# A change to a kernel

A Trainium2 kernel in raw Bass. Each change is traced through the code before it is run; then its result is given, and at the end why.

## The inputs

From the reference program:

~~~python
D_MODEL = 1024
BATCH = 1
SEQ = 256
DEPTH = 2
D_MIX = D_MODEL
HEAD_DIM = 64
RET_HEADS = 4
RET_WIDTH = RET_HEADS * HEAD_DIM
RET_CHUNK = 128
ROPE_BASE = 10000.0
NSA_HEADS = 8
NSA_KV_HEADS = 2
NSA_GROUP = NSA_HEADS // NSA_KV_HEADS
NSA_WIDTH = NSA_HEADS * HEAD_DIM
NSA_KV_WIDTH = NSA_KV_HEADS * HEAD_DIM
CMP_LEN = 32
CMP_STRIDE = 16
SEL_LEN = 64
N_SELECT = 16
WINDOW = 512
NSA_QBLOCK = 64
N_BRANCH = 3
FORCE_SCORE = 1.0e4
LRU_WIDTH = D_MIX - RET_WIDTH - NSA_WIDTH
LRU_BLOCKS = 4
LRU_BLOCK_DIM = LRU_WIDTH // LRU_BLOCKS
CONV_WIDTH = 4
LRU_C = 8.0
DEEPNORM_ALPHA = (2.0 * DEPTH) ** 0.25
DEEPNORM_BETA = (8.0 * DEPTH) ** -0.25
LN_EPS = 1e-5
IN_SIZES = (RET_WIDTH,) * 4 + (NSA_WIDTH,) + (NSA_KV_WIDTH,) * 6 + (NSA_WIDTH, NSA_HEADS * N_BRANCH, LRU_WIDTH, LRU_WIDTH)
D_IN = sum(IN_SIZES)
IN_SPLIT_POINTS = tuple(int(v) for v in np.cumsum(IN_SIZES)[:-1])
N_MIXERS = 2
DSW_GROUPS = ((128, 1), (512, 4), (2048, 16))
DSW_N_GROUPS = len(DSW_GROUPS)
def setup_inputs(seed=0):
    out = dict(first_inputs(seed))
    for name, value in second_inputs(seed + 1).items():
        if name != "x":
            out[name + "_2"] = value
    return out
def setup_inputs(seed=0):
    import zlib
    import numpy as np
    out = dict(_drawn_inputs(seed))
    spreads = {}
    factors = {'nsa_cmp_pos': 4.6,
     'lru_conv_b': 4.727,
     'lru_b_a': 8.0,
     'lru_b_x': 8.0,
     'norm_mix_2': 6.167,
     'norm_ffn_2': 3.516,
     'a_q_gain_2': 8.0,
     'a_k_gain_2': 8.0,
     'b_q_gain_2': 8.0,
     'b_k_gain_2': 8.0}
    for name, (base, spread) in spreads.items():
        noise = np.random.default_rng([zlib.crc32(name.encode()), seed]).standard_normal(out[name].shape)
        drawn = base * np.exp(spread * noise) if base else spread * noise
        out[name] = __import__('jax').numpy.asarray(drawn.astype(out[name].dtype))
    for name, factor in factors.items():
        out[name] = (out[name] * factor).astype(out[name].dtype)
    return out
~~~

## The kernel

This version passes the check below. Parts that the changes do not touch are left out, as marked.

~~~python
import math
from contextlib import ExitStack
import numpy as np
import concourse.bass as bass
from concourse import mybir
S = 256
TT = S // 128
D = 1024
KD = D // 128
HD = 64
LAYERS = 2
D_IN = 3352
# ... lines 13 to 15 left out
ALPHA = (2.0 * LAYERS) ** 0.25
# ... lines 17 to 55 left out
def build(nc, dram, out):
    F = mybir.dt.float32
    FR = mybir.dt.float32r
# ... lines 59 to 62 left out
    BLOCKS = []
    FIRST = {}
    def add_blocks(name, w, row0, rows, col_list, form, use):
        FIRST.setdefault(name, len(BLOCKS))
        for c0, n in col_list:
            BLOCKS.append(dict(w=w, row0=row0, kts=rows // 128, c0=c0, n=n, form=form, use=use,
                               first=True, last=True, act0=0, name=name))
    IN_COLS = [(COL["nq"], 512), (COL["nkc"], 512), (COL["nkw"], 512), (2560, COL["lx"] - 2560)]
    for l in range(LAYERS):
# ... lines 72 to 76 left out
    def add_ffn(l):
        add_blocks(f"up{l}", dram["ffn_w1_2"][l], 0, D, [(512 * i, 512) for i in range(8)], "feat", "relu2")
        FIRST[f"down{l}"] = len(BLOCKS)
        for c in range(2):
            for k in range(4):
                BLOCKS.append(dict(w=dram["ffn_w2_2"][l], row0=k * D, kts=8, c0=512 * c, n=512, form="tok",
# ... lines 83 to 91 left out
    NB = len(BLOCKS)
    CHUNKS = [(b, j) for b in range(NB) for j in range(BLOCKS[b]["kts"] // 4)]
    CHUNK0 = [sum(x["kts"] // 4 for x in BLOCKS[:b]) for b in range(NB + 1)]
    RAW = 3
    RING = 4
    PAIRED = [FIRST["out0"], FIRST["in1"], FIRST["out1"], FIRST["dsw"]]
# ... lines 98 to 103 left out
    def freed(b, half):
        before = sum(d["last"] for d in BLOCKS[:b])
        return before - bank(b, half) + half + 1 if paired(b) else before + 1
    def used(c):
        return sum(j < BLOCKS[b]["kts"] // 4 - 1 for b, j in CHUNKS[:c + 1])
# ... lines 109 to 111 left out
    ACT0 = [sum(ACTS[:i]) // 2 for i in range(11)]
    TRANS0 = [sum(n // 2 - c for n, c in zip(ACTS[:i], LRU_CHUNK)) for i in range(10)]
# ... lines 114 to 122 left out
    EMPTIED = {c: (empties(*c), 1 + sum(empties(*o) == empties(*c) for o in ORDER[:i])) for i, c in enumerate(ORDER)}
# ... lines 124 to 126 left out
    with ctx:
        def sb(name, shape, dt=F):
            return ctx.enter_context(nc.sbuf_tensor(name, shape, dt))
        def sem(name):
            return ctx.enter_context(nc.semaphore(name))
# ... lines 132 to 135 left out
        w_raw = sb("w_raw", [128, RAW, 4, 512])
        w_hi = sb("w_hi", [128, RING, 4, 512], FR)
        w_lo = sb("w_lo", [128, RING, 4, 512], FR)
# ... lines 139 to 150 left out
        conv_w = sb("conv_w", [128, LAYERS, 2, 4])
        lru_v = sb("lru_v", [128, LAYERS, 4, 2])
        lru_hb = sb("lru_hb", [128, LAYERS, 2, 2])
        lru_sp = sb("lru_sp", [128, LAYERS * 2])
        lam_exp = sb("lam_exp", [128, LAYERS * 2])
        lam_p = sb("lam_p", [128, 4, LAYERS * 2])
# ... lines 157 to 159 left out
        gate_w = sb("gate_w", [128, LAYERS, 2, 2, 128])
# ... lines 161 to 169 left out
        with nc.sbuf_tensor("area", [128, AREA], F) as area:
# ... lines 171 to 210 left out
        ln_f = cut(12288, 16, "p (v k) -> p v k", v=2)
        ln_fs = cut(12304, 16, "p (v k) -> p v k", v=2)
        qkv = cut(0, 9216, "p (t n) -> p t n", t=TT)
        sq = [cut(at, 1024, "p (t n) -> p t n", t=TT) for at in (9216, 13312)]
        stage = cut(10240, 3072, "p (s c n) -> p s c n", s=2, c=6)
        big_P = cut(13312, 2304, "p (s n) -> p s n", s=2)
        big_PT = cut(15616, 1536, "p (s n) -> p s n", s=4)
        bias_T = cut(17152, 1536, "p (s n) -> p s n", s=2)
        hot = cut(TT * 2840 + 4608, 1536, "p (k n) -> p k n", k=4)
        vec = cut(TT * 2840 + 6144, 1536, "p (k n) -> p k n", k=4)
        ps = [ctx.enter_context(nc.psum_tensor(f"ps{i}", [128, 512], F)) for i in (0, 1)]
        ps23 = ctx.enter_context(nc.psum_tensor("ps23", [128, 1024], F))
        ps4, ps5, ps6, ps7 = [ctx.enter_context(nc.psum_tensor(f"ps{i}", [128, 512], F)) for i in (4, 5, 6, 7)]
        tr_bank = [ps4, ps5]
        nsa_bank = [ps4, ps5, ps23[:, 0:512], ps23[:, 512:1024], ps6, ps7]
        act_bank = [ps4, ps5, ps23[:, 0:512], ps23[:, 512:1024]]
        bias_vec = nc.dram_tensor("bias_vec", [4, 16, 384], F, kind="Internal").ap()
# ... lines 228 to 233 stand in the diff
        consts_in = sem("consts_in")
        ident_in = sem("ident_in")
        x_in = [sem("x_in0"), sem("x_in1")]
        hot_in = sem("hot_in")
        gatew_zero = sem("gatew_zero")
        relb_in = sem("relb_in")
        relb_one = sem("relb_one")
        cw_in = sem("cw_in")
        ln_in = sem("ln_in")
        y_ready = sem("y_ready")
        ln_norm = sem("ln_norm")
        ln_fs_done = sem("ln_fs_done")
        scaled_done = sem("scaled_done")
        at_ps = sem("at_ps")
        at_hi = sem("at_hi")
        at_lo = sem("at_lo")
        vec_ps = sem("vec_ps")
# ... lines 251 to 303 left out
        dve_step = sem("dve_step")
# ... lines 305 to 309 left out
                 "up0": FFN0_U, "moba": MOBA_U, "mobao": MOBA_Y, "up1": FFN1_U}
        def y_bank(i):
            return (ps23[:, 0:512], ps23[:, 512:1024], ps4, ps5)[i]
        def bank_of(a, i):
            return y_bank(i) if a in (Y0, Y1, DSW_Y, MOBA_Y) else act_bank[i]
        def t_bank(ph, u, g):
            return (ps4, ps5, ps[0])[g] if ph == 2 else ps4 if ph < 2 else tr_bank[u % 2]
        def stage_plan(ph, p):
            first = p < 2
            b23 = (ps4, ps5) if first else (ps[0], ps[1])
            if ph == 3:
                return [(b23[c], [0], c) for c in range(2)]
            return [(tr_bank[c], [0, 1], c) for c in range(2)] + [(b23[c], [2], c) for c in range(2)]
        USED_BY = ["in0", "out0", "in1", "out1", "dsw", "dswo", "up0", "moba", "mobao", "up1"]
        last_block = {}
        for b, d in enumerate(BLOCKS):
            last_block[d["name"]] = b
        def blocks(name):
# ... lines 328 to 333 stand in the diff
        def tiles(b, half):
            return Y_ORDER if BLOCKS[b]["use"] == "deepnorm" and half == 0 else list(range(BLOCKS[b]["kts"]))
        def split_after(b, half):
            c = CHUNK0[b + 1] - 1 if half else CHUNK0[b]
            return [c + RING] if c + RING < len(CHUNKS) and (half or BLOCKS[b]["kts"] == 8) else []
        HIDDEN0 = {0: 0, 1: 16}
        AHEAD_A = [2, 1] + [2] * 12 + [0, 2]
        AHEAD_B = [3, 0] + [2] * 12 + [0, 2]
        block = ctx.enter_context(nc.Block())
        @block.sync
        def _(sp):
# ... lines 345 to 351 stand in the diff
            rows = out[0].rearrange("(t p) d -> p t d", p=128)
            for half in range(2):
                sp.wait_ge(acc_free[half], free_count(NB) - 1)
            sp.dma_start(rows[:, :, 0:512], x[:, :, 0:512]).then_inc(out_done, 16)
            for half in range(2):
                sp.wait_ge(acc_free[half], free_count(NB))
                sp.dma_start(rows[:, half, 512:1024], x[:, half, 512:1024]).then_inc(out_done, 16)
# ... lines 359 to 364 stand in the diff
                    pool.wait_ge(lru_y, l)
                    pool.wait_ge(ret_done, l)
                for v in range(2):
                    pool.dma_start(cw[:, v], dram["nsa_cmp_w"][l, v].rearrange("(m q) e -> q m e", q=128)).then_inc(cw_in, 16)
                for v in range(2):
                    for e in range(2):
                        pool.dma_start(cmp_pos[64 * e:64 * e + 64, v, :],
                                       dram["nsa_cmp_pos"][l, v].rearrange("(m e) d -> e d m", e=2)[e]).then_inc(cw_in, 16)
                if l == 0:
                    pool.wait_ge(vec_sb, 1)
                    pool.dma_start(bias_vec[0:3, 0:8].rearrange("k h m -> h k m"), vec[0:8, 0:3, :]).then_inc(vec_out, 16)
                    pool.dma_start(bias_vec[3, 0:16], vec[0:16, 3, :]).then_inc(vec_out, 16)
                b = FIRST[f"in{l}"] + 1
                for half in range(2):
                    pool.wait_ge(acc_free[half], free_count(b) + 1)
                pool.wait_ge(relb_one, 1)
                for v in range(2):
                    c0 = COL[("nkc", "nvc")[v]]
# ... lines 383 to 386 left out
                if l == 0:
                    for m in range(LAYERS):
# ... lines 389 to 392 left out
                    for m in range(LAYERS):
# ... lines 394 to 402 left out
            pool.wait_ge(w_hi_done, 2)
            with nc.allow_non_contiguous_dma(reason="vectors of one element per partition"):
                pool.dma_start(hot[0:33], dram["c_hot"]).then_inc(hot_in, 16)
                pool.dma_start(relb[0:32, :], dram["rel_bias_2"]).then_inc(relb_in, 16)
                for dst, src in ((rope, "c_rope"), (decay, "c_decay"),
                                 (causal, "c_causal"), (cmp_mask, "c_cmp_mask"), (cmp_any, "c_cmp_any"),
                                 (head_of, "c_head_of"), (half_of, "c_half_of"), (rep, "c_rep")):
                    n = len(dst.shape)
                    pool.dma_start(dst[tuple([slice(None)] * n)], dram[src]).then_inc(consts_in, 16)
                compression_operands(0)
                for i, nm in enumerate(("a_q_gain_2", "a_k_gain_2", "b_q_gain_2", "b_k_gain_2")):
                    for e in range(2):
                        pool.dma_start(qk_g[64 * e:64 * e + 64, i:i + 1], dram[nm][0].rearrange("(p o) -> p o", o=1)).then_inc(small_in, 16)
                for l in range(LAYERS):
                    pool.dma_start(norm_g[:, l], dram["norm_mix_2"][l].rearrange("(c p) -> p c", p=128)).then_inc(small_in, 16)
                    pool.dma_start(norm_g[:, 2 + l], dram["norm_ffn_2"][l].rearrange("(c p) -> p c", p=128)).then_inc(small_in, 16)
                for l in range(LAYERS):
                    if l:
                        compression_operands(l)
                    pool.wait_ge(y_ready, 2 * l + 2)
                    pool.wait_ge(lru_y, l + 1)
# ... lines 424 to 429 stand in the diff
                        pool.wait_ge(x_new, TT * LAYERS)
                        pool.wait_ge(vec_out, 32)
                    elif u == DSW_HEADS or u == DSW_HEADS + 1:
                        for half in range(2):
                            pool.wait_ge(acc_free[half], free_count(FIRST["moba"]))
                    else:
                        pool.wait_ge(ttr_done, g - 2 + 1)
                    if u < DSW_HEADS:
                        src = bass.AP(bias_vec.tensor, u * 384, [[1, 128], [16 * 384, 3], [1, S]])
                        dst = bias_T[:, u % 2, :].rearrange("p (g n) -> p g n", g=3)
                    else:
                        src = bass.AP(bias_vec.tensor, (3 * 16 + u - DSW_HEADS) * 384, [[1, 128], [1, S]])
                        dst = bias_T[:, u % 2, 0:S]
                    pool.dma_start(dst, src).then_inc(bias_in[u % 2], 16)
        SMALL = 16 * (8 + LAYERS * 2)
        @block.tensor
        def _(pe):
            def operand(b, half, k):
                name = BLOCKS[b]["name"]
                if name.startswith("down") and half == 0:
                    pe.wait_ge(hl_done, HIDDEN0[int(name[-1])] + (BLOCKS[b]["act0"] + k) // 2 + 1)
                elif name in ("in1", "dsw") and b == FIRST[name]:
                    pe.wait_ge(at_lo, ACT0[NEEDS[name]] + 2 * half + k // 4 + 1)
                elif name in ("out0", "out1") and b == FIRST[name] and half == 0:
                    pe.wait_ge(at_lo, ACT0[NEEDS[name]] + Y_ORDER.index(k) // 2 + 1)
                elif b == FIRST[name] and half == 0:
                    a = NEEDS[name]
                    pe.wait_ge(at_lo, min(ACT0[a] + LRU_CHUNK[a] + k // 2 + 1, ACT0[a + 1]))
            def token_steps(b, half, ks):
                d = BLOCKS[b]
                n = d["n"]
                hidden = d["name"].startswith("down")
                o = ps[bank(b, half)][:, 0:n]
                order = tiles(b, half)
                for k in ks:
                    c = CHUNK0[b] + k // 4
                    first, last = d["first"] and k == order[0], d["last"] and k == order[-1]
# ... lines 467 to 473 stand in the diff
                        ah = h_hi[:, d["act0"] + k, 128 * half:128 * half + 128]
                        al = h_lo[:, d["act0"] + k, 128 * half:128 * half + 128]
                    else:
                        ah = act_hi[:, k, 128 * half:128 * half + 128]
                        al = act_lo[:, k, 128 * half:128 * half + 128]
                    wh, wl = w_hi[:, c % RING, k % 4, 0:n], w_lo[:, c % RING, k % 4, 0:n]
                    pe.matmul(o, ah, wh, start=first, stop=False)
                    pe.matmul(o, ah, wl, start=False, stop=False)
                    mm = pe.matmul(o, al, wh, start=False, stop=last)
                    if k == order[-1]:
                        mm.then_inc(acc_ready, 1)
                    elif half == 1 and k % 4 == 3:
                        mm.then_inc(w_used, 1)
                    yield
            def tokens(b, half, ks):
                for _ in token_steps(b, half, ks):
                    pass
# ... lines 491 to 497 stand in the diff
                    o = ps[f // 2][:, (f % 2) * S:(f % 2) * S + S]
                    cols = slice(128 * f, 128 * f + 128)
                    for k in range(4 * j, 4 * j + 4):
                        if f == 0 and k % 2 == 0:
                            operand(b, 0, k)
                        wh, wl = w_hi[:, c % RING, k % 4, cols], w_lo[:, c % RING, k % 4, cols]
                        early = k < 4 and d["use"] == "relu2"
                        ah = early_acts[:, 0, k, :] if early else act_hi[:, k, :]
                        al = early_acts[:, 1, k, :] if early else act_lo[:, k, :]
                        pe.matmul(o, wh, ah, start=k == 0 and f % 2 == 0, stop=False)
                        pe.matmul(o, wh, al, start=False, stop=False)
                        mm = pe.matmul(o, wl, ah, start=False, stop=k == 7 and f % 2 == 1)
                        if k == 4 * j + 3:
                            if j == 1 and f % 2 == 1:
                                mm.then_inc(acc_ready, 1)
                            elif j == 0 and f == 3:
                                mm.then_inc(w_used, 1)
# ... lines 515 to 520 left out
            def chunk_steps(b, j):
                if BLOCKS[b]["form"] == "feat":
# ... lines 523 to 526 left out
            def part(b, j, halfway=None):
                if BLOCKS[b]["form"] == "feat":
                    features(b, j, halfway)
                    return
                ks = range(4 * j, 4 * j + 4) if BLOCKS[b]["kts"] == 8 else range(2 * j, 2 * j + 2)
# ... lines 532 to 563 left out
            def residual_acts(name, part):
                for t in range(TT):
                    pe.wait_ge(acc_free[t], free_count(last_block[name]) + part)
# ... lines 567 to 621 left out
            def retention_output(l):
                pe.wait_ge(rs_sb, RET_HEADS * l + RET_HEADS)
                for half in range(2):
                    pe.wait_ge(acc_free[half], free_count(FIRST[f"out{l}"]))
# ... lines 626 to 725 left out
            def attention(ph, units):
                pairs = units // 2
                for half in range(2):
                    pe.wait_ge(acc_free[half], free_count(FIRST[("dswo", "mobao")[ph - 2]]))
                for u in range(units):
# ... lines 731 to 733 left out
                    if u + 2 < units:
# ... lines 735 to 741 left out
                    if u == units - 2 and ph != 2:
                        transpose_acts(Y_OF[ph], y, 0, (0,))
                    if u == units - 1:
                        transpose_acts(Y_OF[ph], y, 0, (1,) if ph != 2 else (0,))
                    unit(ph, u, "output")
            def nsa_transposes(l, chunks, before):
                for half in range(2):
                    pe.wait_ge(acc_free[half], free_count(FIRST[f"in{l}"] + before))
# ... lines 750 to 795 left out
            def lru_gates(l):
                pe.wait_ge(gate_in, 16 * 8 * LAYERS)
# ... lines 798 to 803 left out
            def hybrid(l):
                gemms(f"in{l}", 2)
                f, o = FIRST[f"in{l}"], FIRST[f"out{l}"]
# ... lines 807 to 852 left out
            for l in range(LAYERS):
# ... lines 854 to 867 left out
        def _(act):
            def split_hi(c):
                b, j = CHUNKS[c]
                n = BLOCKS[b]["n"]
                act.wait_ge(w_arrived[c % RAW], 16 * (c // RAW + 1))
                if c >= RING:
                    was, part = CHUNKS[c - RING]
                    if part < BLOCKS[was]["kts"] // 4 - 1:
                        act.wait_ge(w_used, used(c - RING))
                    else:
                        act.wait_ge(acc_ready, ready(was, 1))
                act.activation(w_hi[:, c % RING, :, 0:n], w_raw[:, c % RAW, :, 0:n], ACT.Copy).then_inc(w_hi_done, 1)
# ... lines 880 to 883 left out
            def take(b, half):
                d = BLOCKS[b]
# ... lines 886 to 892 left out
                if d["use"] == "proj":
                    dst = proj if d["name"].startswith("in") else qkv
                    if dst is proj and d["c0"] == COL["nq"]:
                        act.activation(dst[:, half, d["c0"]:d["c0"] + n].rearrange("p (j g d) -> p g j d", j=4, g=2),
                                       ps[at].rearrange("p (g j d) -> p g j d", j=4, g=2), ACT.Copy).then_inc(acc_free[at], 1)
                    else:
                        act.activation(dst[:, half, d["c0"]:d["c0"] + n], ps[at][:, 0:n], ACT.Copy,
                                       scale=1.0 if dst is proj else rstd[:, 0, half:half + 1]).then_inc(acc_free[at], 1)
                if d["use"] == "qk":
                    i = b - FIRST["dsw"] if d["name"] == "dsw" else 6 + b - FIRST["moba"]
# ... lines 903 to 905 left out
                    act.activation(sq[i % 2][:, half, :], ps[at][:, :], ACT.Square).then_inc(acc_free[at], 1)
                if d["use"] == "lru":
                    act.activation(lru_T[:, 2 * half:2 * half + 2, :].rearrange("p c n -> p (c n)"), ps[at][:, :], ACT.Copy).then_inc(acc_free[at], 1)
                if d["use"] == "relu2":
                    l = int(d["name"][-1])
                    g = HIDDEN0[l] + 2 * (b - FIRST[d["name"]]) + half
                    if g >= 2:
                        act.wait_ge(h_done, g - 1)
                    act.activation(y[:, 0, 512 * (g % 2):512 * (g % 2) + 512], ps[at][:, :], ACT.Relu).then_inc(acc_free[at], 1)
            def after_half(b, half, also=None):
                if half == 0 and b == 0:
                    take(b, 0)
                    split_hi(RING - 1)
                elif half == 0:
                    if also:
                        also()
                    splits(b, 0)
                    take(b, 0)
                else:
# ... lines 925 to 927 left out
                    if b == 0:
                        splits(b, 0)
                    splits(b, 1)
                if BLOCKS[b]["use"] == "relu2":
                    l = int(BLOCKS[b]["name"][-1])
                    hidden_hi(HIDDEN0[l] + 2 * (b - FIRST[BLOCKS[b]["name"]]) + half)
            def after_pair(b, begin=None):
# ... lines 935 to 938 left out
                splits(b, 0)
                take(b, 1)
                splits(b, 1)
                splits(b + 1, 0)
                take(b + 1, 1)
                splits(b + 1, 1)
            def splits(b, half):
                for c in split_after(b, half):
                    split_hi(c)
# ... lines 948 to 998 left out
            def units(ph, n, hooks={}, start=None):
# ... lines 1000 to 1058 left out
            def hybrid(l):
                gemms(f"in{l}", 2)
                b = FIRST[f"in{l}"] + 2
                splits(b, 0)
# ... lines 1063 to 1068 left out
                splits(b, 1)
                units(l, 16, start="both")
                def gates():
                    for half in range(2):
                        act.wait_ge(acc_free[half], free_count(b + 2))
                    act.activation(y[:, :, 256:768], proj[:, :, COL["ng"]:COL["ng"] + 512], ACT.Tanh, scale=0.5)
                    act.activation(gate_c[:, :, :], proj[:, :, COL["ngl"]:COL["ngl"] + 24], ACT.Tanh, scale=0.5).then_inc(tanh_done, 1)
                def retention_gate():
                    for half in range(2):
                        act.wait_ge(acc_free[half], free_count(b + 5))
                    act.activation(y[:, :, 0:256], proj[:, :, COL["rg"]:COL["rg"] + 256], ACT.Tanh, scale=0.5).then_inc(tanh_done, 1)
                def hook1():
                    take(b + 1, 0)
                    take(b + 1, 1)
                    gates()
                def hook4():
                    if l == 0:
                        act.wait_ge(lam_abs, 1)
                        act.activation(lam_exp[:, :], lam_exp[:, :], ACT.Exp, scale=-1.0).then_inc(lam_e, 1)
# ... lines 1088 to 1094 stand in the diff
                    take(b + 2, 1)
                def hook7():
                    lru_gates(l)
                def hook8():
                    take(b + 3, 0)
                    splits(b + 3, 0)
                def hook9():
                    lru_decay(l)
                    take(b + 3, 1)
                def hook11():
                    act.wait_ge(stg_ps, STG0[l] + 7)
                    act.activation(ret_T[:, 0:2, :].rearrange("p c n -> p (c n)"), ps7[:, :], ACT.Copy).then_inc(stg_a, 1)
                    lru_root(l)
                def hook12():
                    take(b + 4, 0)
# ... lines 1110 to 1122 stand in the diff
                a, i = (Y0, Y1)[l], Y_TILES[n]
                act.wait_ge(at_ps, TRANS0[a] + n + 1)
                act.activation(act_hi[:, 2 * i:2 * i + 2, :].rearrange("p k n -> p (k n)"), y_bank(n)[:, :], ACT.Copy).then_inc(at_hi, 1)
            lru_gate_out = y[:, :, 768:1024]
            def lru_gates(l):
                act.wait_ge(lru_z, l + 1)
                for i in range(2):
                    for c in range(2):
                        act.activation(lru_w[:, 1 + i, c, :], (ps7, ps5)[i][:, S * c:S * c + S], ACT.Tanh,
                                       bias=lru_hb[:, l, i, c:c + 1], scale=0.5)
                act.activation(lru_gate_out, lru_T[:, 2:4, :], ACT.Tanh, scale=0.5).then_inc(lru_th, 1)
            def lru_decay(l):
                act.wait_ge(lru_nla, l + 1)
                nla = lru_w[:, 1, :, :].rearrange("p c n -> p (c n)")
                act.activation(lru_w[:, 0, :, :].rearrange("p c n -> p (c n)"), nla, ACT.Exp, scale=-1.0)
                act.activation(lru_w[:, 3, :, :].rearrange("p c n -> p (c n)"), nla, ACT.Tanh).then_inc(lru_at, 1)
            def lru_root(l):
                act.wait_ge(lru_v2, l + 1)
                v2 = lru_w[:, 3, :, :].rearrange("p c n -> p (c n)")
                act.activation(v2, v2, ACT.Sqrt).then_inc(lru_m, 1)
            def lru_operand(l):
                act.wait_ge(lru_y, l + 1)
                act.wait_ge(acc_ready, 2 * last_block[f"in{l}"] + 2)
                act.activation(act_hi[:, 6:8, :].rearrange("p c n -> p (c n)"), lru_w[:, 1, :, :].rearrange("p c n -> p (c n)"), ACT.Copy).then_inc(at_hi, 1)
            def square_sums(i):
                if i:
                    for half in range(2):
                        act.wait_ge(acc_free[half], free_count(FIRST[("", "up0", "moba", "up1")[i]]))
                for t in range(TT):
                    if i == 0:
                        act.wait_ge(x_new, TT * (LAYERS - 1) + t + 1)
# ... lines 1154 to 1163 left out
            for c in range(1, RING - 1):
                split_hi(c)
            for l in range(LAYERS):
                hybrid(l)
                for t in range(TT):
                    splits(FIRST[f"out{l}"] + t, 0)
                    splits(FIRST[f"out{l}"] + t, 1)
                    normalized_scaled(l, t)
            gemms("dsw", begin=lambda: square_sums(0), also={(7, 0): lambda: units(2, DSW_HEADS, start="stage"), (7, 1): lambda: units(2, DSW_HEADS, start="first"),
                                                             (8, 0): lambda: units(2, DSW_HEADS, start="second")})
            units(2, DSW_HEADS)
            acts_hi(DSW_Y, 4, chunks=(1,))
            gemms("dswo", also={(1, 0): lambda: acts_hi(FFN0_U, KD, 2, (0, 1), False)})
            gemms("up0", also={(0, 0): lambda: residual_rest(FFN0_U, 2, 1)})
            gemms("down0", also={(7, 0): lambda: acts_hi(MOBA_U, KD, 1, (0, 1), False)})
            gemms("moba", also={(0, 0): lambda: residual_rest(MOBA_U, 1, 2), (4, 1): lambda: units(3, MOBA_HEADS, start="stage"),
                                (5, 0): lambda: units(3, MOBA_HEADS, start="first"), (5, 1): lambda: units(3, MOBA_HEADS, start="second")})
            units(3, MOBA_HEADS)
            acts_hi(MOBA_Y, KD, chunks=(2, 3))
            gemms("mobao", also={(1, 0): lambda: acts_hi(FFN1_U, KD, 3, (0, 1), False)})
            gemms("up1", also={(0, 0): lambda: residual_rest(FFN1_U, 3, 3)})
            gemms("down1")
        @block.vector
        def _(dve):
            steps = [0]
            def done(ins):
                steps[0] += 1
                ins.then_inc(dve_step, 1)
                dve.wait_ge(dve_step, steps[0])
# ... lines 1193 to 1198 stand in the diff
                hi = w_hi[:, c % RING, :, 0:n]
                lo = w_lo[:, c % RING, :, 0:n]
                dve.tensor_tensor(lo, w_raw[:, c % RAW, :, 0:n], hi.bitcast(F), ALU.subtract).then_inc(w_lo_done, 1)
            def rsqrt(v, scale, eps, o, finish=None):
                n = v.shape[-1]
                m, a, c = st[:, 2, 0:n], st[:, 3, 0:n], st[:, 4, 0:n]
                done(dve.tensor_scalar(m, v, scale, eps, ALU.mult, ALU.add))
                done(dve.tensor_scalar(a.bitcast(I32), m.bitcast(I32), 1, None, ALU.logical_shift_right))
                done(dve.tensor_scalar(o.bitcast(I32), a.bitcast(I32), -1.0, float(0x5F3759DF), ALU.mult, ALU.add))
                for i in range(3):
                    done(dve.tensor_tensor(a, o, o, ALU.mult))
                    done(dve.scalar_tensor_tensor(out=c, in0=a, scalar=-0.5, in1=m, op0=ALU.mult, op1=ALU.mult))
                    (finish if finish and i == 2 else done)(dve.scalar_tensor_tensor(out=o, in0=c, scalar=1.5, in1=o, op0=ALU.add, op1=ALU.mult))
            def take(b, half):
                d = BLOCKS[b]
                n = d["n"]
                if not d["last"]:
                    return
                at = bank(b, half)
                if d["use"] in ("deepnorm", "residual"):
                    dve.wait_ge(acc_ready, ready(b, half))
                    r = x[:, half, d["c0"]:d["c0"] + n]
                    if d["use"] == "deepnorm":
                        dve.scalar_tensor_tensor(out=r, in0=r, scalar=ALPHA, in1=ps[at][:, 0:n],
                                                 op0=ALU.mult, op1=ALU.add).then_inc(acc_free[at], 1)
                    else:
                        w = rstd[:, 1, half:half + 1] if d["name"].startswith("down") else 1.0
                        dve.scalar_tensor_tensor(out=r, in0=ps[at][:, 0:n], scalar=w, in1=r,
                                                 op0=ALU.mult, op1=ALU.add).then_inc(acc_free[at], 1)
                if d["use"] == "qk" and half == 1:
                    for t in range(TT):
                        dve.wait_ge(acc_free[bank(b, t)], freed(b, t))
                    i = b - FIRST[d["name"]]
# ... lines 1232 to 1238 left out
                if d["use"] == "relu2":
                    l = int(d["name"][-1])
                    g = HIDDEN0[l] + 2 * (b - FIRST[d["name"]]) + half
                    dve.wait_ge(acc_free[at], freed(b, half))
                    r = y[:, 0, 512 * (g % 2):512 * (g % 2) + 512]
                    dve.tensor_tensor(y[:, 1, 512 * (g % 2):512 * (g % 2) + 512], r, r, ALU.mult).then_inc(h_done, 1)
            def hidden_lo(g):
# ... lines 1246 to 1248 left out
                dve.tensor_tensor(h_lo[:, k:k + 2, :].rearrange(flat), y[:, 1, 512 * (g % 2):512 * (g % 2) + 512],
                                  h_hi[:, k:k + 2, :].rearrange(flat).bitcast(F), ALU.subtract).then_inc(hl_done, 1)
            def after_half(b, half, also=None):
                if half == 0 and b == 0:
                    take(b, 0)
                    split_lo(RING - 1)
                elif half == 0:
                    if also:
                        also()
                    splits(b, 0)
                    take(b, 0)
                else:
# ... lines 1261 to 1263 left out
                    if b == 0:
                        splits(b, 0)
                    splits(b, 1)
                if BLOCKS[b]["use"] == "relu2":
                    l = int(BLOCKS[b]["name"][-1])
                    hidden_lo(HIDDEN0[l] + 2 * (b - FIRST[BLOCKS[b]["name"]]) + half)
            def after_pair(b, begin=None):
# ... lines 1271 to 1274 left out
                splits(b, 0)
                take(b, 1)
                splits(b, 1)
                splits(b + 1, 0)
                take(b + 1, 1)
                splits(b + 1, 1)
            def splits(b, half):
                for c in split_after(b, half):
                    split_lo(c)
# ... lines 1284 to 1295 left out
            def lru_params():
                dve.wait_ge(lru_in, 16 * 6 * LAYERS)
                done(dve.tensor_scalar(lru_hb[:, :, :, :], lru_v[:, :, 1:3, :], 0.5, None, ALU.mult))
                lam = lru_v[:, :, 3, :]
                le = lam_exp[:, :].rearrange("p (l c) -> p l c", l=LAYERS)
# ... lines 1301 to 1311 left out
                done(dve.tensor_scalar(lam_p[:, 3].rearrange("p (l c) -> p l c", l=LAYERS), lam, -1.0, 0.0, ALU.mult, ALU.max))
                done(dve.tensor_scalar(lam_p[:, 3], lam_p[:, 3], 4.0, None, ALU.mult))
                done(dve.scalar_tensor_tensor(out=lru_sp[:, :], in0=pl, scalar=8.0, in1=lam_p[:, 3], op0=ALU.mult, op1=ALU.add))
            def acts_lo(a, kts, gain=None, chunks=None):
                for i in range(kts // 2) if chunks is None else chunks:
                    dve.wait_ge(at_hi, ACT0[a] + LRU_CHUNK[a] + i + 1)
                    if gain is None:
                        hi = act_hi[:, 2 * i:2 * i + 2, :].rearrange("p k n -> p (k n)").bitcast(F)
                        lo = act_lo[:, 2 * i:2 * i + 2, :].rearrange("p k n -> p (k n)")
                        dve.tensor_tensor(lo, bank_of(a, i)[:, :], hi, ALU.subtract).then_inc(at_lo, 1)
                    else:
                        early = a in (FFN0_U, FFN1_U) and i < 2
                        hi, lo = (early_acts[:, 0], early_acts[:, 1]) if early else (act_hi, act_lo)
                        for k in (2 * i, 2 * i + 1):
                            ins = dve.scalar_tensor_tensor(
                                out=lo[:, k, :], in0=act_bank[i][:, S * (k % 2):S * (k % 2) + S],
                                scalar=norm_g[:, gain, k:k + 1], in1=hi[:, k, :].bitcast(F),
                                op0=ALU.mult, op1=ALU.subtract)
# ... lines 1330 to 1333 left out
            def rotate():
# ... lines 1335 to 1342 left out
                for e in range(2):
                    ins = dve.tensor_tensor(part(rot, 0, e), part(rot, 0, e), part(rot_b, 0, e), (ALU.subtract, ALU.add)[e])
                ins.then_inc(rot_done, 1)
            def units(ph, n, hooks={}, start=None):
# ... lines 1347 to 1464 left out
            def retention_norm(l, step):
                if step == 0:
# ... lines 1467 to 1469 left out
                    dve.tensor_tensor(cen, ret_o, spread(st[:, 1, 0:1], [(1, 8), (0, HD)]), ALU.subtract).then_inc(ro_used, 1)
# ... lines 1471 to 1511 left out
            def compressed_logits(l):
# ... lines 1513 to 1518 left out
                dve.tensor_tensor(rows, rows, spread(st[:, 0, 0:1], [(1, 16), (0, 16)]), ALU.subtract).then_inc(cmp_l, 1)
# ... lines 1520 to 1536 left out
            def hybrid(l):
                gemms(f"in{l}", 2, begin=(lambda: scale_residual(0)) if l else None)
                b = FIRST[f"in{l}"] + 2
                splits(b, 0)
                dve.wait_ge(vec_out, 32)
                dve.wait_ge(consts_in, 16 * 8)
                nsa_transposed(l, (1, 3))
                splits(b, 1)
                units(l, 16, start="both")
                compression_rows(l)
                def hook0():
                    nsa_transposed(l, (5,))
                    splits(b + 1, 0)
                def hook2():
                    compressed_operands(l)
                    dve.wait_ge(tanh_done, 2 * l + 1)
                    done(dve.tensor_scalar(gate_c[:, :, :], gate_c[:, :, :], 1.0, 0.25, ALU.add, ALU.mult))
                    splits(b + 1, 1)
# ... lines 1555 to 1564 stand in the diff
                def hook6():
                    compressed_output(l)
                    lru_conv(l, 1)
                def hook10():
                    for half in range(2):
                        dve.wait_ge(acc_free[half], free_count(b + 4))
                    rotate()
                    lru_square(l)
                def hook11():
                    dve.wait_ge(stg_ps, STG0[l] + 8)
                    dve.tensor_copy(ret_T[:, 2:4, :].rearrange("p c n -> p (c n)"), ps5[:, :]).then_inc(stg_d, 1)
                    splits(b + 3, 1)
                def hook12():
                    decay_scores(l, 0)
                    decay_scores(l, 1)
                    lru_scan(l, 0)
                    lru_scan(l, 1)
                def hook13():
                    decay_scores(l, 2)
# ... lines 1584 to 1594 stand in the diff
                units(l, 16, {0: hook0, 1: lambda: compressed_rows(l), 2: hook2, 3: hook3, 4: hook4, 5: hook5, 6: hook6,
                              7: lambda: splits(b + 2, 1), 8: lambda: lru_gate(l), 9: lambda: splits(b + 3, 0),
                              10: hook10, 11: hook11, 12: hook12, 13: hook13, 14: hook14, 15: hook15})
                mixed_lo(l, 1)
                if l == 0:
                    gain_products()
                mixed_lo(l, 2)
            def mixed_lo(l, n):
                a, i = (Y0, Y1)[l], Y_TILES[n]
                dve.wait_ge(at_hi, ACT0[a] + LRU_CHUNK[a] + n + 1)
                dve.tensor_tensor(act_lo[:, 2 * i:2 * i + 2, :].rearrange("p k n -> p (k n)"), y_bank(n)[:, :],
                                  act_hi[:, 2 * i:2 * i + 2, :].rearrange("p k n -> p (k n)").bitcast(F), ALU.subtract).then_inc(at_lo, 1)
# ... lines 1607 to 1612 stand in the diff
                done(dve.tensor_scalar(xc[:, c, :], xv, w[:, 3:4], lru_v[:, l, 0, c:c + 1], ALU.mult, ALU.add))
                for s in (1, 2, 3):
                    ins = dve.scalar_tensor_tensor(out=xc[:, c, s:S], in0=xv[:, 0:S - s], scalar=w[:, 3 - s:4 - s],
                                                   in1=xc[:, c, s:S], op0=ALU.mult, op1=ALU.add)
                    if s < 3:
                        done(ins)
                ins.then_inc(lru_xc, 1)
            def lru_gate(l):
                dve.wait_ge(lru_th, l + 1)
                xc, th_r, ti = flat_lru[0], lru_w[:, 1], flat_lru[2]
                dve.scalar_tensor_tensor(out=ti, in0=ti, scalar=1.0, in1=xc, op0=ALU.add, op1=ALU.mult)
                for c in range(2):
                    ins = dve.tensor_scalar(th_r[:, c, :], th_r[:, c, :], 1.0, lru_sp[:, 2 * l + c:2 * l + c + 1], ALU.add, ALU.mult)
                ins.then_inc(lru_nla, 1)
                done(dve.scalar_tensor_tensor(out=lru_gate_out, in0=lru_gate_out, scalar=1.0, in1=lru_T[:, 2:4, :], op0=ALU.add, op1=ALU.mult))
            def lru_square(l):
                a, rf, tf = flat_lru[0], flat_lru[1], flat_lru[3]
                dve.wait_ge(lru_at, l + 1)
# ... lines 1631 to 1640 left out
            def lru_operand(l):
                dve.wait_ge(at_hi, ACT0[2 * l + 1] + 1)
                dve.wait_ge(lru_y, l + 1)
                dve.tensor_tensor(act_lo[:, 6:8, :].rearrange("p c n -> p (c n)"), flat_lru[1],
                                  act_hi[:, 6:8, :].rearrange("p c n -> p (c n)").bitcast(F), ALU.subtract).then_inc(at_lo, 1)
            def deepnorm(l, t, c):
                b = FIRST[f"out{l}"] + c
                take(b, t)
                dve.wait_ge(acc_free[c], freed(b, t))
                done(dve.bn_stats(bn[:, t, 6 * c:6 * c + 6], x[:, t, 512 * c:512 * c + 512]))
            def layer_norm(l):
                b = FIRST[f"out{l}"]
# ... lines 1653 to 1658 left out
                splits(b, 0)
                deepnorm(l, 1, 0)
                splits(b, 1)
# ... lines 1662 to 1664 left out
                splits(b + 1, 0)
                splits(b + 1, 1)
# ... lines 1667 to 1669 left out
            def normalize(l, t):
                done(dve.bn_aggr(mv[:, t, :], bn[:, t, :]))
                rsqrt(mv[:, t, 1:2], 1.0, 1e-5, st[:, 1, t:t + 1])
                dve.tensor_scalar(x[:, t, :], x[:, t, :], mv[:, t, 0:1], st[:, 1, t:t + 1],
                                  ALU.subtract, ALU.mult).then_inc(ln_norm, 1)
            def normalized_split(l, t):
                a = (X1, DSW_U)[l]
                for i in (2 * t, 2 * t + 1):
# ... lines 1678 to 1681 left out
                    dve.tensor_tensor(lo, scaled, hi.bitcast(F), ALU.subtract).then_inc(at_lo, 1)
# ... lines 1683 to 1693 left out
            split_lo(0)
            acts_lo(X0, KD, chunks=(2, 3))
            for c in range(1, RING - 1):
                split_lo(c)
            for l in range(LAYERS):
                hybrid(l)
                layer_norm(l)
            gemms("dsw", begin=lambda: rms(0), also={(7, 0): lambda: units(2, DSW_HEADS, start="stage"), (7, 1): lambda: units(2, DSW_HEADS, start="first"),
                                                     (8, 0): lambda: units(2, DSW_HEADS, start="second")})
            units(2, DSW_HEADS)
# ... lines 1704 to 1707 left out
            gemms("moba", also={(0, 0): lambda: residual_rest(MOBA_U, 1, 2), (4, 1): lambda: units(3, MOBA_HEADS, start="stage"),
                                (5, 0): lambda: units(3, MOBA_HEADS, start="first"), (5, 1): lambda: units(3, MOBA_HEADS, start="second")})
            units(3, MOBA_HEADS)
# ... lines 1711 to 1727 left out
~~~

## The check

Each version is built for the chip and then run in the instruction-level simulator with its race detector on. The run must end, and the outputs must be finite and agree with the reference within bounds. A version can fail by a data race, a semaphore race, a deadlock, NaN or inf, wrong values, a read of memory that it has not written, or a refusal by the build. The simulator fills memory that was never written with NaN and refuses most reads of bytes that still belong to an earlier tile.

## Change 1, to the kernel above

~~~diff
--- before.py
+++ after.py
@@ -228,6 +228,7 @@
         w_arrived = [sem(f"w_arrived{i}") for i in range(RAW)]
         w_hi_done = sem("w_hi_done")
         w_lo_done = sem("w_lo_done")
+        w_lo_pool = sem("w_lo_pool")
         w_used = sem("w_used")
         acc_ready = sem("acc_ready")
         acc_free = [sem("acc_free0"), sem("acc_free1")]
@@ -328,6 +329,10 @@
             return range(FIRST[name], last_block[name] + 1)
         def free_count(b):
             return sum(d["last"] for d in BLOCKS[:b])
+        ON_POOL = sorted(CHUNK0[FIRST[f"out{l}"]] + i for l in range(LAYERS) for i in (6, 7))
+        def low_part(c):
+            on_pool = sum(p <= c for p in ON_POOL)
+            return (w_lo_pool, on_pool) if c in ON_POOL else (w_lo_done, c + 1 - on_pool)
         BIAS_BLOCK = 0
         Y_TILES = [1, 0, 2]
         Y_ORDER = [6, 7, 2, 3, 0, 1, 4, 5]
@@ -345,7 +350,7 @@
             for c, (b, j) in enumerate(CHUNKS):
                 d = BLOCKS[b]
                 if c >= RAW:
-                    sp.wait_ge(w_lo_done, c - RAW + 1)
+                    sp.wait_ge(*low_part(c - RAW))
                 r0 = d["row0"] + 512 * j
                 src = d["w"][r0:r0 + 512, d["c0"]:d["c0"] + d["n"]].rearrange("(k p) n -> p k n", p=128)
                 sp.dma_start(w_raw[:, c % RAW, :, 0:d["n"]], src).then_inc(w_arrived[c % RAW], 16)
@@ -359,6 +364,12 @@
             sp.wait_ge(out_done, 16 * 3)
         @block.gpsimd
         def _(pool):
+            def split_lo(c):
+                b, j = CHUNKS[c]
+                n = BLOCKS[b]["n"]
+                pool.wait_ge(w_hi_done, c + 1)
+                pool.tensor_tensor(w_lo[:, c % RING, :, 0:n], w_raw[:, c % RAW, :, 0:n], w_hi[:, c % RING, :, 0:n].bitcast(F),
+                                   ALU.subtract).then_inc(w_lo_pool, 1)
             def compression_operands(l):
                 if l:
                     pool.wait_ge(y_ready, 2 * l)
@@ -424,6 +435,8 @@
                     for i, nm in enumerate(("ln_g", "ln_b")):
                         pool.dma_start(ln_v[:, i, :], dram[nm][l].partition_broadcast(128)).then_inc(ln_in, 16)
                         pool.dma_start(ln_f[:, i, :], dram[nm][l].rearrange("(c p) -> p c", p=128)).then_inc(ln_in, 16)
+                    for i in (6, 7):
+                        split_lo(CHUNK0[FIRST[f"out{l}"]] + i)
                 for u in range(DSW_HEADS + MOBA_HEADS):
                     g = UNIT0[2] + u
                     if u < 2:
@@ -467,7 +480,7 @@
                     if first and freed(b, half) > 1:
                         pe.wait_ge(acc_free[bank(b, half)], freed(b, half) - 1)
                     if half == 0 and k == [t for t in order if t // 4 == k // 4][0]:
-                        pe.wait_ge(w_lo_done, c + 1)
+                        pe.wait_ge(*low_part(c))
                     if k % 2 == 0:
                         operand(b, half, k)
                     if hidden:
@@ -491,7 +504,7 @@
             def feature_steps(b, j):
                 d = BLOCKS[b]
                 c = CHUNK0[b] + j
-                pe.wait_ge(w_lo_done, c + 1)
+                pe.wait_ge(*low_part(c))
                 for f in range(4):
                     if j == 0 and f % 2 == 0:
                         pe.wait_ge(acc_free[f // 2], freed(b, f // 2) - 1)
@@ -1088,7 +1101,6 @@
                     act.wait_ge(cmp_l, l + 1)
                     act.activation(cmp_L, cmp_L, ACT.Exp).then_inc(cmp_p, 1)
                     take(b + 2, 0)
-                    splits(b + 2, 0)
                 def hook5():
                     act.wait_ge(cmp_t, l + 1)
                     act.activation(cmp_PT, ps7[:, 0:256], ACT.Copy).then_inc(cmp_pt, 1)
@@ -1110,13 +1122,11 @@
                     splits(b + 4, 0)
                 def hook13():
                     take(b + 4, 1)
+                    lru_operand(l)
                     retention_gate()
-                def hook14():
-                    lru_operand(l)
-                    splits(b + 4, 1)
-                units(l, 16, {0: lambda: splits(b + 1, 0), 1: hook1, 2: lambda: splits(b + 1, 1), 4: hook4, 5: hook5,
+                units(l, 16, {0: lambda: splits(b + 1, 0), 1: hook1, 2: lambda: splits(b + 1, 1), 3: lambda: splits(b + 2, 0), 4: hook4, 5: hook5,
                               6: lambda: splits(b + 2, 1), 7: hook7, 8: hook8, 9: hook9, 10: lambda: splits(b + 3, 1), 11: hook11,
-                              12: hook12, 13: hook13, 14: hook14, 15: lambda: mixed_hi(l, 0)})
+                              12: hook12, 13: hook13, 14: lambda: splits(b + 4, 1), 15: lambda: mixed_hi(l, 0)})
                 mixed_hi(l, 1)
                 mixed_hi(l, 2)
             def mixed_hi(l, n):
@@ -1193,6 +1203,8 @@
             def spread(ap, dims):
                 return bass.AP(ap.tensor, ap.offset, [ap.ap[0], *[list(d) for d in dims]])
             def split_lo(c):
+                if c in ON_POOL:
+                    return
                 b, j = CHUNKS[c]
                 n = BLOCKS[b]["n"]
                 dve.wait_ge(w_hi_done, c + 1)
@@ -1555,10 +1567,10 @@
                 def hook3():
                     compressed_logits(l)
                     gate_silu(l, 256, 512, COL["ng"])
+                    splits(b + 2, 0)
                 def hook4():
                     if l == 0:
                         lru_params()
-                    splits(b + 2, 0)
                 def hook5():
                     compressed_weights(l)
                     lru_conv(l, 0)
@@ -1584,11 +1596,11 @@
                     decay_scores(l, 3)
                     splits(b + 4, 0)
                 def hook14():
+                    lru_operand(l)
                     dve.wait_ge(tanh_done, 2 * l + 2)
                     done(gate_silu(l, 0, 256, COL["rg"]))
                     for step in range(4):
                         retention_norm(l, step)
-                    lru_operand(l)
                 def hook15():
                     splits(b + 4, 1)
                     mixed_lo(l, 0)
@@ -1607,6 +1619,7 @@
             lru_gate_out = y[:, :, 768:1024]
             flat_lru = [lru_w[:, i].rearrange("p c n -> p (c n)") for i in range(4)]
             def lru_conv(l, c):
+                dve.wait_ge(acc_free[0], free_count(FIRST[f"in{l}"] + 4) + 1)
                 xc = lru_w[:, 0]
                 w = conv_w[:, l, c]
                 xv = lru_T[:, c, :]
~~~

### Trace

1. The diff, in order.
 - New semaphore `w_lo_pool`.
 - `ON_POOL` and `low_part(c)`: chunks CHUNK0[out l]+6 and +7 move to another semaphore, and the others wait for `c + 1 - on_pool` on `w_lo_done`.
 - The SP refill wait of `w_raw` uses `low_part(c - RAW)`.
 - GpSimd gets a `split_lo`, called twice per layer after the ln loads.
 - Two PE waits use `low_part(c)`.
 - ACT: `splits(b + 2, 0)` moves from hook4 to hook 3; `lru_operand` moves from hook14 to hook13.
 - DVE: `split_lo` skips ON_POOL; `splits(b + 2, 0)` moves from hook4 to hook3; `lru_operand` moves to the front of hook14; `lru_conv` gains a wait on `acc_free[0]`.

2. Which chunks go to GpSimd? `deepnorm` uses blocks FIRST[out]+0 and +1, each with 8 k-tiles, so out holds chunks +0..+3. Chunks +4,+5 are the first block of in1 (dsw for l=1), and +6,+7 the second. `split_after(out+1, 0)` gives CHUNK0[out]+2+4 = +6, and half 1 gives +7. DVE therefore skips exactly the splits made by `splits(b + 1, 0)` and `splits(b + 1, 1)` in `layer_norm`.

3. Counts. Let P be CHUNK0[out0]+6. For c = P-1, `on_pool` is 0 and the wait is P on `w_lo_done`; DVE has made P increments. For c = P the wait is (w_lo_pool, 1), for P+1 (w_lo_pool, 2). For P+2, on_pool = 2 and the wait is P+1; DVE has then done P-1+1 chunks plus P+2, which is P+1. In layer 1 the GpSimd values are 3 and 4. Each semaphore has one incrementing engine in a fixed order, so no other increment meets a wait.

4. Does a waiter now miss a chunk, since one counter no longer covers all earlier chunks? SP loops over every c and waits on each c-3. PE waits at the first k of each chunk in `order`: for Y_ORDER that is k=6 for chunk 1 and k=2 for chunk 0, so both are met. `feature_steps` waits at each j. Every chunk is named individually.

5. GpSimd operands: `w_lo`, `w_raw` and `w_hi` are all SBUF, fp32-sized, over 128 partitions; two tensor inputs are legal there, and PSUM, which the Trainium skill's GPSIMD page forbids, is not touched. RAW on `w_raw`: `pool.wait_ge(w_hi_done, c + 1)` follows ACT's own `w_arrived` wait. WAR on the `w_lo` slot: split_hi(c) waits for `w_used` or `acc_ready` of chunk c-4, so PE has left the slot. Overwriting `w_raw` waits for low_part. Overwriting `w_hi` at c+4 waits for PE matmuls that themselves followed the `w_lo_pool` wait. The cycle closes on all three buffers.

6. Can GpSimd reach the splits in time? They follow waits on `y_ready` 2l+2 and `lru_y` l+1 and the ln DMA issues. Those loads already feed the layer norm before in1. compression_operands(1), which waits for in1's second block in `acc_free`, comes in the next trip, after the l=0 splits. The split itself waits for `w_hi_done`, which ACT gives after PE uses chunks out+2 and out+3. No cycle appears.

7. DVE lost two `w_hi_done` waits in `layer_norm`. Did act_lo of X1 depend on them? `normalized_split` for t runs after `deepnorm(l, t, 1)`, whose `take` waits for `acc_ready` of that half; PE has finished reading those 128 columns. Not needed.

8. ACT `splits(b + 2, 0)` before `take(b + 2, 0)`: chunk CHUNK0[b+2]+4 waits for `w_used` of part 0 of b+2. `feature_steps` sets that at j=0, f=3, before any acc_ready of j=1. PE needs the takes of b+1, in hook1, for part 0. The printed PE schedule for units is left out; part 0 must precede the half that hook4 takes. DVE's hook3 follows ACT's hook 3, and ACT's hook4 waits for `cmp_l`, which DVE raises earlier in hook3, before its split. Split order stays monotone on both engines.

9. What did the old place of that split order? DVE's `split_lo` in hook4 followed ACT's `take(b + 2, 0)`, so lru_T chunks 0 and 1 were written before `lru_conv` in hook5. Is it lost? The new `dve.wait_ge(acc_free[0], free_count(FIRST[f"in{l}"] + 4) + 1)` names block FIRST+4 = b+2. Half 0 writes `lru_T[:, 0:2]` and increments acc_free[0]. That is the same count as `freed` = before+1 for an unpaired block. `lru_conv(l, 1)` reads chunk 1, also half 0. Closed. Chunks 2 and 3 are read in `lru_gate` behind `lru_th`, raised by ACT after both takes.

10. ACT `lru_operand` in hook13 waits for `lru_y`, raised by DVE's scan, which is called in hook12. Could ACT at 13 stall DVE at 12? ACT hook9 already waits on DVE hook8 (`lru_nla`), and ACT hook11 on DVE hook10 (`lru_v2`); the offset is the same. `acc_ready` 2*last_block+2 is block b+4 half 1, already awaited by `take(b + 4, 1)`. So act_hi 6:8 is free.

11. DVE `lru_operand` at the front of hook14 waits for `at_hi` ACT0+1, from ACT hook13; DVE hook10 waits on ACT hook9 alike. It writes act_lo 6:8 after PE finished in's last block, through ACT's wait. It reads flat_lru[1] behind `lru_y`. `retention_gate` follows in hook13 and needs nothing from DVE hook14. No cycle, and the at_lo order (lru first, then mixed) is unchanged.

12. Weighing: no fault was found. The riskiest new access is `lru_conv` reading `lru_T` without the old implied order; the added `acc_free[0]` wait closes it. The GpSimd write of `w_lo` is closed by `w_hi_done` and `low_part`. The remaining risk is in the left-out PE unit schedule. The forecast is a pass.

Verdict before the run: it passes the check (chance of passing: 85 in 100).

### Result

The version passed the check.

## Why change 1 passed

A near version failed with a data race:

~~~text
RaceCondition: Single-core race (core 0)
READ(area) without proper synchronization with prior op WRITE(area) which is Activation instruction #58, but this READ is only synchronized with Activation instructions through #57.
Prior Instruction I-6426 : ACT Activation wait:S[acc_ready]>=9 out=[dt.float32@area_set+16432:[[19008, 128], [1, 512]]] in=[dt.float32@ps0_set:[[512, 128], [1, 512]], 0, 1, 0] func=ActivationFunctionType.Copy  update:S[acc_free0]++1
[cut]
~~~

From that version to this one:

~~~diff
--- before.py
+++ after.py
@@ -1620,4 +1620,5 @@
             flat_lru = [lru_w[:, i].rearrange("p c n -> p (c n)") for i in range(4)]
             def lru_conv(l, c):
+                dve.wait_ge(acc_free[0], free_count(FIRST[f"in{l}"] + 4) + 1)
                 xc = lru_w[:, 0]
                 w = conv_w[:, l, c]
~~~

The move of `splits(b + 2, 0)` to hook 3 on ACT and DVE is where this could most easily have broken. Before it, ACT ran `take(b + 2, 0)` and then the split, so DVE's `dve.wait_ge(w_hi_done, c + 1)` in hook4 also ordered `lru_conv` behind the write of `lru_T`. With the split ahead of the take, that wait proves nothing about the take.

The added line `dve.wait_ge(acc_free[0], free_count(FIRST[f"in{l}"] + 4) + 1)` restores the order. In layer 0 its value is 5, which ACT's take of half 0 of block 4 raises.

The near version differs only by this line. Its message blames ACT's Copy with `S[acc_ready]>=9` (2*4 + 1: block 4, half 0), 512 elements per partition from `ps0` into `area`, updating `acc_free0`. That matches the `lru` branch of `take`. The reader was synchronized with ACT only through #57, one short of #58. The message cuts off the reader; `lru_conv(l, 0)` is likely. The rule comes from the message: a read needs synchronization with the prior write.

On GpSimd, `pool.wait_ge(w_hi_done, c + 1)` and `low_part` order the two subtractions moved in each layer.

On a chip. No chip run of this version is shown, and a pass in the simulator leaves that open.

The trace in hindsight. The forecast was right. Step 9 decided it: it saw that moving the split removes the implied order and that the new `acc_free[0]` wait names block FIRST+4 at half 0; the near run confirms exactly this. The pass settles, in the simulator, the doubt of step 12 about the left-out PE unit schedule, and the no-cycle findings of steps 6, 8, 10 and 11. Steps 7, 8 and 10 leaned partly on left-out lines: the order inside `layer_norm`, the PE schedule, and the bodies of the scan and of ACT's `take`.

To carry over. When a wait-bearing step such as a weight split is moved ahead of another write on the producing engine, check which reads relied on that wait for the write, and that an explicit wait with the right block and half replaces it.
